# A change to a kernel

A Trainium2 kernel in raw Bass. Each change is traced through the code before it is run; then its result is given, and at the end why.

## The inputs

From the reference program:

~~~python
D_MODEL = 1024
BATCH = 1
SEQ = 512
DEPTH = 1
DEC_BATCH = 8
DEC_SEQ = 4
PAST_LEN = 2048
PAGE_SIZE = 128
SSD_HEADS = 8
SSD_HEAD_DIM = 64
SSD_INNER = SSD_HEADS * SSD_HEAD_DIM
SSD_GROUPS = 2
SSD_STATE = 128
SSD_CONV = 4
SSD_CHUNK = 128
CONV_DIM = SSD_INNER + 2 * SSD_GROUPS * SSD_STATE
ATT_HEADS = 8
ATT_HEAD_DIM = 64
ATT_INNER = ATT_HEADS * ATT_HEAD_DIM
IDX_HEADS = 8
IDX_DIM = 64
TOPK_MAX = 256
Q_BLOCK = 128
N_BUCKETS = 32
MAX_DISTANCE = 128
MEM_TOKENS = 256
MEM_HEADS = 4
MEM_HEAD_DIM = 128
MEM_INNER = MEM_HEADS * MEM_HEAD_DIM
PEER_HEADS = 8
PEER_KEYS = 128
PEER_EXPERTS = PEER_KEYS * PEER_KEYS
PEER_HALF = 128
PEER_QDIM = 2 * PEER_HALF
PEER_TOPK = 16
PEER_BLOCK = 128
MIX_WIDTH = SSD_INNER + ATT_INNER
IN_SPLITS = (SSD_INNER, CONV_DIM, SSD_HEADS, ATT_INNER, ATT_INNER, ATT_INNER, IDX_HEADS * IDX_DIM, IDX_DIM, IDX_HEADS)
IN_COLS = sum(IN_SPLITS)
ALPHA = (2.0 * DEPTH) ** 0.25
BETA = (8.0 * DEPTH) ** -0.25
LN_EPS = 1e-5
~~~

The reference program's inputs, by name, type and shape:

~~~text
x_prompt: float32 [1, 512, 1024]
mem_prompt: float32 [1, 256, 1024]
x_sample: float32 [8, 4, 1024]
cache_k: float32 [161, 128, 8, 64]
cache_v: float32 [161, 128, 8, 64]
cache_kidx: float32 [161, 128, 64]
cache_mem_k: float32 [8, 256, 4, 128]
cache_mem_v: float32 [8, 256, 4, 128]
state_ssm: float32 [8, 8, 64, 128]
state_conv: float32 [8, 3, 1024]
page_table: int32 [8, 16]
w_in: float32 [1024, 3664]
conv_w: float32 [4, 1024]
conv_b: float32 [1024]
dt_bias: float32 [8]
a_log: float32 [8]
d_skip: float32 [8]
ssd_norm_w: float32 [512]
rel_bias: float32 [32, 8]
w_out: float32 [1024, 1024]
ln1_g: float32 [1024]
ln1_b: float32 [1024]
w_cq: float32 [1024, 512]
w_ck: float32 [1024, 512]
w_cv: float32 [1024, 512]
w_co: float32 [512, 1024]
ln2_g: float32 [1024]
ln2_b: float32 [1024]
peer_wq: float32 [1024, 2048]
peer_subkeys: float32 [8, 2, 128, 128]
peer_u: float32 [16384, 1024]
peer_v: float32 [16384, 1024]
ln3_g: float32 [1024]
ln3_b: float32 [1024]
~~~

## The kernel

This version passes the check below. Parts that the changes do not touch are left out, as marked.

~~~python
import itertools
from contextlib import ExitStack
import numpy as np
import concourse.bass as bass
from concourse import mybir
F32 = mybir.dt.float32
F32R = mybir.dt.float32r
I32 = mybir.dt.int32
U32 = mybir.dt.uint32
ALU = mybir.AluOpType
ACT = mybir.ActivationFunctionType
AX_X = mybir.AxisListType.X
P = 128
D = 1024
# ... lines 15 to 20 left out
STILE = NTILE - 1
# ... lines 22 to 29 left out
PH, NKEYS, TOPK = 8, 128, 16
# ... lines 31 to 63 left out
class Ctx:
# ... lines 65 to 71 left out
    def keep(self, stack, name, shape, side="left"):
        return stack.enter_context(self.nc.sbuf_tensor(name, shape, F32, side=side))
# ... lines 74 to 98 left out
def pick_rounds(c, link, sc, t, first, end):
    V, nk, last = c.nc.vector, (t + 1) * P, min(256, SEQ // 4) // 8
    for i in range(first, end):
# ... lines 102 to 105 left out
def load_kidx(c, eng, first, end, arrived):
    for n in range(first, min(end, NB * NPAGE)):
# ... lines 108 to 112 left out
def stage_front(c):
# ... lines 114 to 116 left out
    with ExitStack() as es:
        def sb(name, shape, dt=F32):
            return es.enter_context(nc.sbuf_tensor(name, shape, dt))
# ... lines 120 to 191 left out
        def slot(name):
# ... lines 193 to 195 left out
        with nc.Block() as block:
# ... lines 197 to 251 left out
            def _(pe):
                def take(name):
                    if at[name] >= 2:
                        pe.wait_ge(f["emptied"], at[name] - 1)
                    return slot(name)
# ... lines 257 to 343 left out
                def outputs(t):
# ... lines 345 to 359 left out
                    elif t:
# ... lines 361 to 469 left out
            def _(act):
# ... lines 471 to 476 left out
                def conv_input(j):
                    src = slot(("x", j, 0))
                    empty(("x", j, 0), [(convin_p[:, j, 3:3 + HALF], src[:, 0:HALF])])
                    src, n = slot(("x", j, 1)), SEQ - HALF
# ... lines 481 to 490 left out
                def gate(t):
# ... lines 492 to 495 left out
                    nc.scalar.activation(z[0:n, t], slot(("z", t))[0:n], ACT.Silu).then_inc(f["emptied"], 1)
                def value(t):
                    empty(("v", t), [(c.v[0:rows(t), t], slot(("v", t))[0:rows(t)])])
                def halves(kind, j, dst):
                    for q in range(2):
                        empty((kind, j, q), [(dst[:, q * HALF:(q + 1) * HALF], slot((kind, j, q))[:, 0:HALF])])
                def memory(j):
# ... lines 503 to 506 left out
                    empty(("mem", j), [(c.mkT[:, j] if j < MH else mvT[:, j % 2], slot(("mem", j))[:, 0:MEM])])
                def memory_rows(j):
                    dst = (mko if j < MH else c.mv)[:, :, (j % MH) * P:(j % MH + 1) * P]
                    empty(("memrow", j), [(dst, slot(("memrow", j))[:, 0:MEM].rearrange("p (m n) -> p m n", m=2))])
                def conv_rows(i):
                    empty(("crow", i), [(crow[:, i * 512:(i + 1) * 512], slot(("crow", i))[0:NROWS])])
                def key_rows(j):
# ... lines 514 to 516 left out
                    empty(("krow", j), [(krow[0:n, j % 3], slot(("krow", j))[0:n])])
# ... lines 518 to 543 left out
                src = slot(("small",))
# ... lines 545 to 556 left out
                empty(("bias",), [(bias_row[:], slot(("bias",))[0:H, 0:3 * P])])
# ... lines 558 to 807 left out
def stage_attention(c):
# ... lines 809 to 812 left out
    NKC = PAST // 512
# ... lines 814 to 820 left out
    with ExitStack() as es:
        def sb(name, shape, dt=F32):
            return es.enter_context(nc.sbuf_tensor(name, shape, dt))
# ... lines 824 to 830 left out
        LS = sb("logitsS", [P, 2, NKEY])
# ... lines 832 to 868 left out
        def slot(n):
# ... lines 870 to 872 left out
        def unit(kind, i, b):
            return (kind * 2 * NST + i) * HB + b
        def used(i):
            return (z["log_mm"], i + 1 + i // NST) if i < 2 * NST else (v_used, i - 2 * NST + 1)
        def load_units(eng, parity, first, end):
            for n in range(first + parity, end, 2):
# ... lines 879 to 883 left out
                elif n >= 4:
                    eng.wait_ge(z["idx_mm"], 2 * (NKC + 1))
                for j in range(UP):
                    at = (g * HB + b) * NPAGE + q * UP + j
                    page = eng.value_load(pt[0:1, at:at + 1], min_val=0, max_val=src.shape[0] - 1)
                    eng.dma_start(slot(n)[:, j * 512:(j + 1) * 512],
# ... lines 890 to 892 left out
        with nc.Block() as block:
# ... lines 894 to 905 left out
            def _(pe):
# ... lines 907 to 985 left out
                def k_step(i):
# ... lines 987 to 998 left out
                    for b in range(HB):
                        pe.wait_ge(*arrived(unit(0, i, b)))
                    for k in range(4):
                        for b in range(HB):
                            kk = slot(unit(0, i, b)).rearrange("p (j k n) -> p k j n", j=UP, k=4)
# ... lines 1004 to 1022 left out
                def sample_masks(g):
# ... lines 1024 to 1029 left out
                    for q in range(NKC + 1):
                        n, part = g * (NKC + 1) + q, min(q, NKC - 1)
# ... lines 1032 to 1034 left out
                        nc.tensor.matmul(bank[((7, 3), (6, 5))[g][q % 2]][:, 0:w], exp_rows[part * NS:(part + 1) * NS, g],
                                         mskS[part * NS:(part + 1) * NS, at:at + w], start=True,
# ... lines 1037 to 1049 left out
                def v_step(i):
# ... lines 1051 to 1053 left out
                    for b in range(HB):
                        pe.wait_ge(*arrived(unit(1, i, b)))
                    for j in range(UP):
                        for b in range(HB):
                            ins = nc.tensor.matmul(bank[7 - g][b * HT:(b + 1) * HT, :],
                                                   PTS[:, q * UP + j, b * HT:(b + 1) * HT],
                                                   slot(unit(1, i, b))[:, j * 512:(j + 1) * 512],
# ... lines 1061 to 1200 left out
            def _(dve):
# ... lines 1202 to 1235 left out
                def last_rounds(first, end):
                    pick_rounds(c, link, c.sc_last[:], STILE - 1, first, end)
# ... lines 1238 to 1274 left out
                def sample_rounds(first, end):
                    for i in range(first, end):
# ... lines 1277 to 1309 left out
                def mask_logits(g):
                    for q in range(NKC + 1):
# ... lines 1312 to 1314 left out
                        part = LS[:, g, q * 512:q * 512 + w]
                        link(V.tensor_tensor_reduce(out=part, in0=part, in1=bank[((7, 3), (6, 5))[g][q % 2]][:, 0:w], scale=-1.0,
# ... lines 1317 to 1352 left out
def stage_mix_memory(c):
# ... lines 1354 to 1356 left out
    with ExitStack() as es:
        def sb(name, shape, dt=F32):
            return es.enter_context(nc.sbuf_tensor(name, shape, dt))
# ... lines 1360 to 1386 left out
        with nc.Block() as block:
# ... lines 1388 to 1554 left out
            def _(act):
                used = itertools.count(1)
                def sqrt(st, i, pre, done):
                    act.wait_ge(pre, i + 1)
                    nc.scalar.activation(st[0:rows(i), 14:15], st[0:rows(i), 14:15], ACT.Sqrt).then_inc(done, 1)
# ... lines 1560 to 1715 left out
class Router:
# ... lines 1717 to 1725 left out
    def part(self, x, found, head, res, part):
        V, link, b = self.V, self.link, self.c.route
        i16, gi = found
        i = head % BATCH
        if part == 0:
            self.top16(b.v16[:, 0], i16[:, i, 0], x[:, 0:NKEYS])
        elif part == 1:
            self.top16(b.v16[:, 1], i16[:, i, 1], x[:, NKEYS:2 * NKEYS])
            link(V.tensor_tensor(b.cand[:].rearrange("p (a b) -> p a b", a=TOPK),
                                 b.v16[:, 0].unsqueeze(2).to_broadcast([P, TOPK, TOPK]),
                                 b.v16[:, 1].unsqueeze(1).to_broadcast([P, TOPK, TOPK]), ALU.add))
        else:
            self.top16(res[:, 2, head * TOPK:(head + 1) * TOPK], gi[:, i], b.cand[:])
    def head(self, x, found, head, res):
        for part in range(3):
            self.part(x, found, head, res, part)
    def convert(self, found, n):
        V, link, b = self.V, self.link, self.c.route
        i16, gi = found
        link(V.tensor_scalar(b.ab[:, 0:n, 0], gi[:, 0:n], 4, None, ALU.logical_shift_right))
        link(V.tensor_scalar(b.ab[:, 0:n, 1], gi[:, 0:n], TOPK - 1, None, ALU.bitwise_and))
        link(V.tensor_copy(b.abf[:, 0:n], b.ab[:, 0:n]))
        link(V.tensor_copy(b.i16f[:, 0:n], i16[:, 0:n]))
    def pick(self, head, res):
        V, link, b, i = self.V, self.link, self.c.route, head % BATCH
        link(V.tensor_tensor(b.eq[:].rearrange("p q s n -> p (q s) n"),
                             b.abf[:, i].rearrange("p q s -> p (q s)").unsqueeze(2).to_broadcast([P, 2 * TOPK, TOPK]),
                             self.c.iota[:, 0:TOPK].unsqueeze(1).to_broadcast([P, 2 * TOPK, TOPK]), ALU.is_equal))
        link(V.tensor_tensor(b.eq[:], b.eq[:], b.i16f[:, i].unsqueeze(2).to_broadcast([P, 2, TOPK, TOPK]), ALU.mult))
        link(V.reduce_sum(res[:, 0:2, head * TOPK:(head + 1) * TOPK], b.eq[:], AX_X))
    def rows_of(self, res, first, n, out):
        V, link, b, s = self.V, self.link, self.c.route, slice(first, first + n)
        link(V.scalar_tensor_tensor(b.idf[:, 0:n], res[:, 1, s], float(NKEYS), res[:, 0, s], ALU.mult, ALU.add))
        src = b.idf[:, 0:n]
        link(V.tensor_copy(out, src.rearrange("p (g s) -> p g s", s=GS) if n == 64 else src), self.c.ids_ready)
class RouteBuffers:
    def __init__(self, c, stack):
        def sb(name, shape, dt=F32):
            return stack.enter_context(c.nc.sbuf_tensor(name, shape, dt))
        self.v16, self.cand = sb("v16", [P, 2, TOPK]), sb("cand", [P, TOPK * TOPK])
        self.first, self.second, self.sample = ((sb("i16_" + n, [P, k, 2, TOPK], U32), sb("gi_" + n, [P, k, TOPK], U32))
                                                for n, k in (("first", BATCH), ("second", BATCH), ("sample", 2)))
        self.ab, self.abf = sb("ab", [P, BATCH, 2, TOPK], U32), sb("abf", [P, BATCH, 2, TOPK])
        self.i16f, self.eq = sb("i16f", [P, BATCH, 2, TOPK]), sb("eq", [P, 2, TOPK, TOPK])
        self.res = c.vecs[:, 0:3 * PH * TOPK].rearrange("p (q n) -> p q n", q=3)
        self.idf = c.vecs[:, 3 * PH * TOPK:3 * PH * TOPK + 64]
        self.SS = sb("S_sample", [P, 2, 2 * NKEYS])
BATCH = 4
ROUTED = 7
GS = 4
NG = NKEYS // GS
GR = GS + 1
def score_programs(c, room):
    nc, A, bank = c.nc, c.A, c.bank
    NJ = 2 * PH
# ... lines 1781 to 1784 left out
    part = [room[:, end - n:end] for n, end in zip(sizes, ends)]
    wq = part[0].rearrange("p (i k n) -> p i k n", i=RING, k=KD)
    sk = part[1].rearrange("p (j n) -> p j n", j=NJ)
    qp = part[2].rearrange("p (i n) -> p i n", i=2)
    S0 = part[3]
    SS = c.route.SS
# ... lines 1791 to 1825 left out
            pe.wait_ge(wq_in[j % RING], 16 * (j // RING + 1))
            if j >= 2:
                pe.wait_ge(q_ev, j - 1)
            for q in range(2):
                for k in range(KD):
                    ins = nc.tensor.matmul(c.pair(j % 2)[:, q], wq[:, j % RING, k],
                                           c.hT[:, k, q * HALF:(q + 1) * HALF],
                                           start=k == 0, stop=k == KD - 1)
            ins.then_inc(q_mm, 1)
            if j:
                scores(j - 1)
        scores(NJ - 1)
    def act_scores(act):
        def scores(j):
            act.wait_ge(s_mm, j + 1)
            if j == 2 * ROUTED:
                act.wait_ge(h_split, 2 * KD)
            quarter = slice(j // 2 % 4 * NS, (j // 2 % 4 + 1) * NS)
            dst, i = (S0, j) if j < 2 * ROUTED else (c.S0_last, j - 2 * ROUTED)
            nc.scalar.activation(dst[:, i * NKEYS:(i + 1) * NKEYS], bank[4 + j % 2][:, 0:P], ACT.Copy)
            nc.scalar.activation(SS[quarter, j // 8, (j % 2) * NKEYS:(j % 2 + 1) * NKEYS],
                                 bank[6 + j % 2][quarter, 0:P], ACT.Copy).then_inc(s_ev, 1)
            nc.scalar.activation(S[:, :, j * NKEYS:(j + 1) * NKEYS],
                                 bank[4 + j % 2][:, P:STILE * P].rearrange("p (t n) -> p t n", t=STILE - 1),
                                 ACT.Copy).then_inc(s_ev, 1)
        for j in range(NJ):
            act.wait_ge(q_mm, j + 1)
            if j >= 2:
                act.wait_ge(s_mm, j - 1)
            nc.scalar.activation(qp[:, j % 2].rearrange("p (c t) -> p c t", c=2), c.pair(j % 2),
                                 ACT.Copy).then_inc(q_ev, 1)
            if j:
                scores(j - 1)
        for n in range(AHEAD):
            act.wait_ge(c.u_in[n], 16)
            nc.scalar.activation(uH[:, n], u[:, n], ACT.Copy).then_inc(c.u_hi, 1)
        scores(NJ - 1)
    def dve_scores(dve):
        V = nc.vector
        for k in range(KD):
            V.tensor_copy(hH[:, k], c.hT[:, k, P:SEQ]).then_inc(h_split, 1)
            dve.wait_ge(h_split, 2 * k + 1)
            V.tensor_tensor(hL[:, k], c.hT[:, k, P:SEQ], hH[:, k].bitcast(F32), ALU.subtract).then_inc(h_split, 1)
        dve.wait_ge(h_split, 2 * KD)
        b = c.route
        router = Router(c, dve, Link(dve, d_own))
        for h in range(ROUTED):
            dve.wait_ge(s_ev, 4 * (h + 1))
            keys = slice(h * 2 * NKEYS, (h + 1) * 2 * NKEYS)
            router.head(S0[:, keys], b.first, h, c.res0)
            router.head(S[:, 0, keys], b.second, h, b.res)
            if h == BATCH - 1:
                router.convert(b.first, BATCH)
                for i in range(BATCH):
                    router.pick(i, c.res0)
                router.rows_of(c.res0, 0, 64, c.ids[:, 0:NG // 2, 0:GS])
                router.convert(b.second, BATCH)
                for i in range(BATCH):
                    router.pick(i, b.res)
                router.head(SS[:, 0], b.sample, 0, c.resS)
        dve.wait_ge(s_ev, 4 * PH)
    return pool_scores, sp_scores, pe_scores, act_scores, dve_scores
TB = 32
NTB = (SEQ - P) // TB
ND = SEQ - P
GCOL = GS * ND
UNIT = 4
U_STEP = 4
# ... lines 1894 to 1900 stand in the diff
AHEAD = 3
RH = 4
RB = 3
RG = 5
PUNIT = P // UNIT
GATE_LEAD = 2
DOT_LAG = 6
RA = 3
BY_DVE = UNIT // 2
STORES = 4
NDOT = NG * GR
def at(r, step, base):
    return base if r is None else r * step + base
def dot_at(k):
    return (k // GS, k % GS) if k < NG * GS else (k - NG * GS, GS)
def gather_u(c, pool, k):
    g, s = dot_at(k)
    pool.wait_ge(c.ids_ready, 1 + min(k // 64, 2))
    if k >= RG:
        pool.wait_ge(c.dot_done, k - RG + 1)
    c.nc.gpsimd.indirect_dma_start(c.ug[:, k % RG], None, c.A["u_rows"].rearrange("j i d -> (j i) d"),
                                   bass.IndirectOffsetOnAxis(ap=c.ids[:, g, s:s + 1], axis=0)
                                   ).then_inc(c.ug_in[k % RG], 16)
def low_u(c, n):
    for d in (slice(0, KD // 2), slice(KD // 2, KD)):
        ins = c.nc.gpsimd.tensor_tensor(c.uL[:, n % RU, d], c.u[:, n % RAW, d],
                                        c.uH[:, n % RU, d].bitcast(F32), ALU.subtract)
    ins.then_inc(c.u_split, 1)
def stage_activate(c):
    nc, A, bank = c.nc, c.A, c.bank
    S, hH, hL = c.S, c.hH, c.hL
    with ExitStack() as es:
        def sb(name, shape, dt=F32):
            return es.enter_context(nc.sbuf_tensor(name, shape, dt))
        u, uH, uL = c.u, c.uH, c.uL
        u_in, u_hi, u_split = c.u_in, c.u_hi, c.u_split
        a = c.acts
        slot_ij = c.bcol[:].rearrange("p b n -> p (b n)").rearrange("p (u q t) -> p u q t", u=PUNIT, q=2)
        slot_g = [c.tri, c.low]
        b = c.route
        gsum = sb("gsum", [P, PH])
        hot = c.hT[:].rearrange("p k n -> p (k n)")[:, 0:RH * 2 * UNIT * P].rearrange("p (r t n) -> p r t n", r=RH, n=P)
        G = sb("Gtile", [P, 2, NKEYS, TB])
        u_mm, u_act, g_mm, g_ev = (c.sem(n) for n in ("u_mm", "u_act", "g_mm", "g_ev"))
        a_stored, G_stored = c.a_stored, [c.sem(f"G_stored{i}") for i in range(2)]
        d_own, hot_ready, gated, distance = c.sem("act_dve"), c.sem("hot_ready"), c.sem("hot_gated"), c.sem("hot_distance")
        g_pre, g_exp, res_ready, res_mm, slots_ready = (c.sem("r_" + n) for n in (
            "g_pre", "g_exp", "res", "res_mm", "slots"))
        BUNIT = TB // UNIT
        NUNIT = ND // UNIT
        pool_scores, sp_scores, pe_scores, act_scores, dve_scores = score_programs(
            c, G[:].rearrange("p a j t -> p (a j t)"))
# ... lines 1953 to 1959 stand in the diff
            n = LEAD
# ... lines 1961 to 1969 stand in the diff
                            n += 1
# ... lines 1971 to 1991 stand in the diff
                n += 1
                for _ in range(more):
                    dot(k)
                    k += 1
                flush(i)
                if i == 0:
                    gates_out(STILE)
                if i == 1:
                    tile_gates(STILE)
            assert n == NKEYS and k == NDOT
        def unit_of(p, st, i):
            return ((p - 1) * TSTEP + st) * U_STEP + i
        def nothing(*_):
            return None
        with nc.Block() as block:
            @block.sync
            def _(sp):
                sp_scores(sp)
                def columns(n):
# ... lines 2011 to 2017 stand in the diff
                for i in range(2):
                    sp.wait_ge(G_stored[i], 16 * STORES * (NTB // 2))
                for i in range(RA):
                    sp.wait_ge(a_stored[i], 16 * len(range(i, GS, RA)))
                sp.dma_start(c.G_group[0], A["gates"][0]).then_inc(c.G_in[0], 16)
                sp.dma_start(c.a_group[0], A["acts"][0:GS].rearrange("j p t -> p j t")).then_inc(c.G_in[0], 16)
            @block.gpsimd
            def _(pool):
                pool_scores(pool)
                def columns(n):
                    n += AHEAD
                    if n < NKEYS:
                        pool.wait_ge(u_hi, n + 1)
                        low_u(c, n)
# ... lines 2032 to 2038 stand in the diff
                def high_u(n):
                    act.wait_ge(u_in[n % RAW], 16 * (n // RAW) + 16)
                    if n >= RU:
                        act.wait_ge(u_mm, n - RU + 1)
                    nc.scalar.activation(uH[:, n % RU], u[:, n % RAW], ACT.Copy).then_inc(u_hi, 1)
                def columns(n):
                    if n + AHEAD < NKEYS:
                        high_u(n + AHEAD)
                    act.wait_ge(u_mm, n + 1)
                    if n >= RA:
                        act.wait_ge(a_stored[n % RA], 16 * (n // RA))
                    nc.scalar.activation(a[:, n % RA], column[n % 4][:, 0:ND], ACT.Gelu_apprx_tanh).then_inc(u_act, 1)
                    act.wait_ge(u_act, n + 1)
                    act.dma_start(A["acts"][n], a[:, n % RA]).then_inc(a_stored[n % RA], 16)
                def gates_out(p):
                    act.wait_ge(g_pre, p + 1)
# ... lines 2055 to 2060 stand in the diff
                                         bank[5][:, 0:2 * P].rearrange("p (q u t) -> p q u t", q=2, t=UNIT),
                                         ACT.Copy).then_inc(slots_ready, 1)
                def evict(n):
                    act.wait_ge(g_mm, n + 1)
                    blk, j = n // BUNIT, n % BUNIT
                    if j == 0 and blk >= 2:
                        act.wait_ge(G_stored[blk % 2], 16 * STORES * (blk // 2))
                    nc.scalar.activation(G[:, blk % 2, :, j * UNIT:(j + 1) * UNIT],
                                         bank[2 + n % RB].rearrange("p (j t) -> p j t", t=UNIT),
                                         ACT.Copy).then_inc(g_ev, 1)
                def store(blk, i):
                    if i == 0:
                        act.wait_ge(g_ev, (blk + 1) * BUNIT)
                    part = slice(i * (NG // STORES), (i + 1) * (NG // STORES))
                    act.dma_start(A["gates"][part, :, blk * (GS * TB):(blk + 1) * (GS * TB)].rearrange("g p n -> p g n"),
                                  G[:, blk % 2].rearrange("p (g j) t -> p g (j t)", j=GS)[:, part]
                                  ).then_inc(G_stored[blk % 2], 16)
                def gate(p, n):
                    k, h = n % PUNIT, n % RH
                    act.wait_ge(slots_ready, p)
                    if n >= RH:
                        act.wait_ge(g_mm, n - RH + 1)
                    for q in range(BY_DVE, UNIT):
                        ins = nc.scalar.activation(hot[:, h, UNIT + q], c.iota[:], ACT.Abs,
                                                   bias=slot_ij[:, k, 1, q:q + 1], scale=-1.0)
                    ins.then_inc(distance, 1)
                    act.wait_ge(hot_ready, n + 1)
                    for q in range(BY_DVE):
                        nc.scalar.activation(hot[:, h, UNIT + q], hot[:, h, UNIT + q], ACT.Copy,
                                             scale=slot_g[0][:, k * UNIT + q:k * UNIT + q + 1])
                    act.wait_ge(distance, n + 1)
                    for q in range(BY_DVE, UNIT):
                        m = k * UNIT + q
                        ins = nc.scalar.activation(hot[:, h, UNIT + q], hot[:, h, UNIT + q], ACT.Relu,
                                                   bias=slot_g[0][:, m:m + 1], scale=slot_g[1][:, m:m + 1])
                    ins.then_inc(gated, 1)
                def unit(p, st, i):
                    n = unit_of(p, st, i)
                    j = n % PUNIT
                    if n:
                        evict(n - 1)
                    if n >= BUNIT and n % BUNIT < STORES:
                        store(n // BUNIT - 1, n % BUNIT)
                    for k in range(j + GATE_LEAD if j else 0, min(j + GATE_LEAD + 1, PUNIT)):
                        gate(p, n - j + k)
                def flush(i):
                    if i == 0:
# ... lines 2108 to 2114 stand in the diff
                V = nc.vector
                link = Link(dve, d_own)
                router = Router(c, dve, link)
                def dot(k):
                    g, s = dot_at(k)
                    dve.wait_ge(c.ug_in[k % RG], 16 * (k // RG + 1))
                    if k == NG * GS:
                        dve.wait_ge(c.h_rep, 48)
                    if k:
                        dve.wait_ge(c.dot_done, k)
                    V.tensor_tensor_reduce(out=c.ug[:, k % RG], in0=c.ug[:, k % RG], in1=c.h[:, STILE if s == GS else 0],
                                           scale=1.0, scalar=0.0, op0=ALU.mult, op1=ALU.add,
                                           accum_out=c.dot[:, g, s:s + 1]).then_inc(c.dot_done, 1)
                def tile_pre(p):
                    gm = gates_of(p).rearrange("p (h s) -> p h s", s=TOPK)
                    n = gm.shape[1]
                    link(V.reduce_max(gsum[:, 0:n], gm, AX_X))
                    link(V.tensor_tensor(gm, gm, gsum[:, 0:n].unsqueeze(2).to_broadcast([P, n, TOPK]),
                                         ALU.subtract), g_pre)
                def tile_gates(p):
                    gm = gates_of(p).rearrange("p (h s) -> p h s", s=TOPK)
                    n = gm.shape[1]
                    dve.wait_ge(g_exp, p + 1)
                    link(V.reduce_sum(gsum[:, 0:n], gm, AX_X))
                    link(V.reciprocal(gsum[:, 0:n], gsum[:, 0:n]))
                    link(V.tensor_tensor(gm, gm, gsum[:, 0:n].unsqueeze(2).to_broadcast([P, n, TOPK]),
                                         ALU.mult), res_ready)
                def unit(p, st, i):
                    n = unit_of(p, st, i)
                    j = n % PUNIT
                    if j == 0:
                        dve.wait_ge(slots_ready, p)
                    if n >= RH:
                        dve.wait_ge(g_mm, n - RH + 1)
                    made = UNIT + BY_DVE
                    V.tensor_tensor(hot[:, n % RH, 0:made], c.iota[:].unsqueeze(1).to_broadcast([P, made, P]),
                                    slot_ij[:, j].rearrange("p q t -> p (q t)")[:, 0:made].unsqueeze(2)
                                    .to_broadcast([P, made, P]), ALU.is_equal).then_inc(hot_ready, 1)
                def scores_of(t, h):
                    return c.S0_last if t == 0 else S[:, t - 1, h * 2 * NKEYS:(h + 1) * 2 * NKEYS]
                def rest_of_first(i):
                    if i < 3:
                        router.part(scores_of(0, ROUTED), b.first, ROUTED, c.res0, i)
                    elif i == 3:
                        router.convert(b.first, BATCH)
                    elif i < 8:
                        router.pick(i, c.res0)
                    else:
                        router.rows_of(c.res0, 64, 64, c.ids[:, NG // 2:NG, 0:GS])
                def rest_of_second(i):
                    if i < 3:
                        router.part(scores_of(1, ROUTED), b.second, ROUTED, b.res, i)
                    elif i == 3:
                        router.convert(b.second, BATCH)
                    else:
                        router.pick(i, b.res)
                def rest_of_sample(i):
                    if i < 3:
                        router.part(b.SS[:, 1], b.sample, 1, c.resS, i)
                    elif i == 3:
                        router.convert(b.sample, 2)
                    elif i < 6:
# ... lines 2177 to 2206 stand in the diff
                    dot(dots)
                    dots += 1
                def spare_dot():
                    if dots < places - 1:
                        next_dot()
                def dots_late(k):
                    nonlocal places
# ... lines 2214 to 2220 stand in the diff
                dve.wait_ge(res_ready, STILE + 1)
            @block.tensor
            def _(pe):
                pe_scores(pe)
                def columns(n):
                    pe.wait_ge(u_split, n + 1)
                    if n >= 4:
                        pe.wait_ge(u_act, n - 3)
                    parts = [(w, x, d) for d in range(KD) for w, x in ((uH, hH), (uH, hL), (uL, hH))]
                    for m, (w, x, d) in enumerate(parts):
# ... lines 2231 to 2238 stand in the diff
                def unit(p, st, i):
                    n = unit_of(p, st, i)
                    pe.wait_ge(gated, n + 1)
                    if n >= RB:
                        pe.wait_ge(g_ev, n - RB + 1)
                    for q in range(UNIT):
# ... lines 2245 to 2251 stand in the diff
    with ExitStack() as es:
        def sb(name, shape, dt=F32):
            return es.enter_context(nc.sbuf_tensor(name, shape, dt))
        vH, vL = sb("vH", [P, GS, D], F32R), sb("vL", [P, GS, D], F32R)
        v_rest, G_rest, a_rest = sb("v_rest", [P, GS - 2, D]), sb("G_rest", [P, GCOL]), sb("a_rest", [P, GS, ND])
        v = c.v_raw + [v_rest[:, j] for j in range(GS - 2)]
        G, a = [c.G_group[0], G_rest[:]], [c.a_group[0], a_rest[:]]
        wf = sb("wf", [P, 2, ND])
        wH, wL = sb("wH", [P, GS, ND], F32R), sb("wL", [P, GS, ND], F32R)
        vg = sb("v_gather", [P, GR, D])
        idx = sb("idx_now", [P, 2, GR], U32)
        gact, gw, wnow = sb("gather_act", [P, NG, GR]), sb("gather_w", [P, NG, GR]), sb("w_now", [P, 2, GR])
        y0, yS = sb("y_first", [P, D]), sb("y_sample", [P, D])
        resid, out = sb("resid3", [P, D]), sb("yout", [P, NTILE, D])
        st, gb = sb("mv3", [P, 16]), sb("ln3", [P, 2, D])
        fin = {n: c.sem("fin_" + n) for n in ("gb", "tile", "sample", "pre", "sqrt", "out", "store")}
        f_own = c.sem("fin_dve")
        d_own = c.sem("exp_dve")
        v_in, G_in = c.v_in, c.G_in
        vg_in = [c.sem(f"vg_in{s}", True) for s in range(GR)]
        w_done, v_split, w_full, w_hi = c.sem("w_done"), c.sem("v_split"), c.sem("w_full"), c.sem("w_hi")
        v_hi, v_mm = c.sem("v_hi"), c.sem("v_mm")
        idx_now, idx_seen = c.sem("idx_now"), c.sem("idx_seen")
        gelu_done, acc0, accS, w_taken = c.sem("gelu_done"), c.sem("acc_first"), c.sem("acc_sample"), c.sem("w_taken")
        g_own = c.sem("gather_w")
        def loop(eng, body):
            body(None, 0)
            body(None, 1)
            with eng.Fori(0, NG // 2 - 2) as r:
                for p in range(2):
                    body(r, 2 + p)
            body(None, NG - 2)
            body(None, NG - 1)
        with nc.Block() as block:
            @block.sync
            def _(sp):
                for j in range(2, GS):
                    sp.dma_start(v[j], A["v_rows"][j]).then_inc(v_in[j], 16)
                for i in range(RA):
                    sp.wait_ge(c.a_stored[i], 16 * len(range(i, NKEYS, RA)))
                def body(r, b):
                    if r is None and b == 0:
                        return
                    g, p = at(r, 2, b), b % 2
                    sp.wait_ge(w_done, g * GS + GS)
                    sp.dma_start(G[p], A["gates"][g] if r is None else
                                 A["gates"][bass.ds(g, 1)].rearrange("a p n -> p (a n)")).then_inc(G_in[p], 16)
                    src = A["acts"][g * GS:(g + 1) * GS] if r is None else A["acts"][bass.ds(g * GS, GS)]
                    sp.dma_start(a[p], src.rearrange("j p t -> p j t")).then_inc(G_in[p], 16)
                    for j in range(GS):
                        n = g * GS + j
                        sp.wait_ge(v_split, n + 1)
                        src = A["v_rows"][n:n + 1] if r is None else A["v_rows"][bass.ds(n, 1)]
                        sp.dma_start(v[j], src.rearrange("a p n -> p (a n)")).then_inc(v_in[j], 16)
                    if r is None and b == 1:
                        sp.dma_start(gb[:], A["ln3"].to_broadcast([P, 2, D])).then_inc(fin["gb"], 16)
                loop(sp, body)
                for i, t in enumerate(FINAL):
                    sp.wait_ge(fin["out"], i + 1)
                    dst = A["y_p"][t * P:(t + 1) * P] if t < STILE else A["y_s"]
                    sp.dma_start(dst, out[0:rows(t), t]).then_inc(fin["store"], 16)
                sp.wait_ge(fin["store"], 16 * NTILE)
            @block.gpsimd
            def _(pool):
                v_table = A["v_rows"].rearrange("j i d -> (j i) d")
                ids = c.ids[:].rearrange("p g s -> p (g s)")
                def gather(p, s):
                    nc.gpsimd.indirect_dma_start(vg[:, s], None, v_table, bass.IndirectOffsetOnAxis(
# ... lines 2320 to 2344 left out
            def _(act):
                def body(r, b):
                    g = at(r, 2, b)
                    for j in range(GS):
# ... lines 2349 to 2352 left out
                        if r is None and (b, j) == (0, 0):
                            nc.scalar.activation(gact[:], c.dot[:], ACT.Gelu_apprx_tanh).then_inc(gelu_done, 1)
# ... lines 2355 to 2357 left out
                for i, t in enumerate(FINAL):
                    n = rows(t)
                    act.wait_ge(fin["pre"], i + 1)
                    nc.scalar.activation(st[0:n, 14:15], st[0:n, 14:15], ACT.Sqrt).then_inc(fin["sqrt"], 1)
            @block.vector
            def _(dve):
# ... lines 2364 to 2397 left out
                def body(r, b):
                    g, p = at(r, 2, b), b % 2
                    first = r is None and b == 0
                    for j in range(GS):
# ... lines 2402 to 2404 left out
                        elif not first:
                            split(r, b - 1, GS - 1)
                        if first and j == GS - 1:
                            gather_weights()
                        if j == (GS - 1 if first else 0):
# ... lines 2410 to 2412 left out
                        if not first:
                            add(r, b, j)
                    for s in range(0 if first else GS, GR):
# ... lines 2416 to 2420 left out
                for i, t in enumerate(FINAL):
# ... lines 2422 to 2424 left out
                    elif t < STILE:
# ... lines 2426 to 2433 left out
                    layer_norm(c, link, resid, st, n, gb, out[:, t], fin["pre"], fin["sqrt"], i + 1, fin["out"])
# ... lines 2435 to 2469 left out
def build(nc, A, upto=99, dump=None):
    c = Ctx(nc, A)
    with c.stack, ExitStack() as right:
# ... lines 2473 to 2517 left out
        c.res0, c.resS = c.keep(c.stack, "res_first", [P, 3, PH * TOPK]), c.keep(c.stack, "res_sample", [P, 3, 2 * TOPK])
        c.ids, c.dot = c.stack.enter_context(nc.sbuf_tensor("gather_ids", [P, NG, GR], U32)), c.keep(c.stack, "dots", [P, NG, GR])
# ... lines 2520 to 2522 left out
        c.S = c.keep(c.stack, "S", [P, STILE - 1, 2 * PH * NKEYS])
# ... lines 2524 to 2529 left out
        with ExitStack() as routed:
            c.route = RouteBuffers(c, routed)
            c.hH = routed.enter_context(nc.sbuf_tensor("hH", [P, KD, ND], F32R))
            c.hL = routed.enter_context(nc.sbuf_tensor("hL", [P, KD, ND], F32R))
            c.S0_last = c.hT[:].rearrange("p k n -> p (k n)")[:, KD * NT - 2 * NKEYS:KD * NT]
            c.ug = c.keep(routed, "u_gather", [P, RG, D])
            c.ug_in = [c.sem(f"ug_in{i}", True) for i in range(RG)]
            c.u = c.keep(routed, "u_raw", [P, RAW, KD, P])
            c.uH, c.uL = (routed.enter_context(nc.sbuf_tensor(n, [P, RU, KD, P], F32R)) for n in ("uH", "uL"))
# ... lines 2539 to 2595 left out
def layouts(x):
# ... lines 2597 to 2606 left out
    out = {
# ... lines 2608 to 2633 left out
        "wq_blk": chunks(x["peer_wq"]).reshape(P, KD, 2 * PH, P).transpose(2, 0, 1, 3),
        "subkeysT": x["peer_subkeys"].reshape(2 * PH, NKEYS, P).transpose(2, 0, 1),
# ... lines 2636 to 2652 left out
def kernel(**inputs):
# ... lines 2654 to 2662 left out
    A["gates"] = nc.dram_tensor("gate_table", [NG, P, GCOL], F32, kind="Internal").ap()
# ... lines 2664 to 2667 left out
~~~

## The check

Each version is built for the chip and then run in the instruction-level simulator with its race detector on. The run must end, and the outputs must be finite and agree with the reference within bounds. A version can fail by a data race, a semaphore race, a deadlock, NaN or inf, wrong values, a read of memory that it has not written, or a refusal by the build. The simulator fills memory that was never written with NaN and refuses most reads of bytes that still belong to an earlier tile. The race detector takes semaphore waits and drains, with what follows from them, as order. Queue order serves between TensorE's matmuls and transposes, except in the row-tile case below; on another engine it does not order a compute instruction's write after an earlier compute instruction's read, whatever the distance. It also counts as data races, when nothing orders them, two engines on one PSUM bank and 32-partition quadrant, reads included; two matmuls from different row tiles of one tiling mode into one bank and quadrant; and two Pool instructions in which different Q7 cores both read or both write the same 16 partitions, the cores being counted from each operand's start partition. A wait on an engine's compute instruction covers its earlier compute instructions. Most reads of SBUF or PSUM bytes last written under another tensor's name are refused, padding included.

## Change 1, to the kernel above

~~~diff
--- before.py
+++ after.py
@@ -1894,7 +1894,7 @@
 TSTEP = P // (UNIT * U_STEP)
 LEAD = 4
 STEP_COLS = ((2, 1) * 4, (5, 5, 5, 5, 5, 5, 4, 4), (5,) * 8, (4, 3) * 4)
-STEP_DOTS = ((1, 1, 1, 0, 0, 2, 2, 2), (6,) * 7 + (5,), (7, 6, 6, 6) * 2, (6,) * 8)
+STEP_DOTS = ((1, 1, 1, 0, 0, 2, 2, 2), (6,) * 5 + (5, 5, 7), (6,) * 7 + (8,), (6,) * 8)
 TAIL_DOTS = (2, 1, 1, 1, 1, 0)
 RAW = 3
 RU = 4
@@ -1953,7 +1953,7 @@
         column = [bank[i] for i in (0, 1, 6, 7)]
         def gates_of(p):
             return c.res0[:, 2] if p == 0 else b.res[:, 2] if p < STILE else c.resS[:, 2]
-        def steps(columns, dot, tile_pre, gates_out, tile_gates, slots_in, unit, route, flush):
+        def steps(columns, dot, tile_pre, gates_out, tile_gates, slots_out, slots_in, unit, route, flush):
             n = k = 0
             for n in range(LEAD):
                 columns(n)
@@ -1961,9 +1961,11 @@
             for p in range(STILE):
                 for st in range(TSTEP):
                     nc_, nd = STEP_COLS[p][st], STEP_DOTS[p][st]
-                    routed, gates = st == (0 if p else 5), st == (0 if p else 7)
-                    if routed:
-                        tile_pre(p)
+                    next_tile = st == TSTEP - 1 and p + 1 < STILE
+                    if p == 0 and st == 5:
+                        tile_pre(0)
+                    if next_tile:
+                        tile_pre(p + 1)
                     for i in range(max(U_STEP, nc_, nd)):
                         if i < nc_:
                             columns(n)
@@ -1971,21 +1973,22 @@
                         if i < nd:
                             dot(k)
                             k += 1
-                        if routed and i == 0:
-                            gates_out(p)
-                        if gates and i == 1:
-                            tile_gates(p)
-                        if st == 0 and i == 4 and p:
+                        if p == 0 and (st, i) == (5, 0):
+                            gates_out(0)
+                        if p == 0 and (st, i) == (6, 1):
+                            tile_gates(0)
+                        if next_tile and i == 0:
+                            gates_out(p + 1)
+                        if next_tile and i == 2:
+                            tile_gates(p + 1)
+                        if next_tile and i == 3:
+                            slots_out(p + 1)
+                        if p and (st, i) == (0, 0):
                             slots_in(p)
-                        if st and i < U_STEP:
+                        if i < U_STEP:
                             if p:
                                 unit(p, st, i)
                             route(p, st, i)
-                    if st == 0:
-                        for i in range(U_STEP):
-                            route(p, st, i)
-                        for i in range(U_STEP if p else 0):
-                            unit(p, st, i)
             tile_pre(STILE)
             for i, more in enumerate(TAIL_DOTS):
                 columns(n)
@@ -2011,7 +2014,7 @@
                     if n >= RAW:
                         sp.wait_ge(u_split, n - RAW + 1)
                         sp.dma_start(u[:, n % RAW], A["uT"][n]).then_inc(u_in[n % RAW], 16)
-                steps(columns, *[nothing] * 8)
+                steps(columns, *[nothing] * 9)
                 sp.wait_ge(res_ready, STILE)
                 for j in range(2):
                     sp.dma_start(c.v_raw[j], A["v_rows"][j]).then_inc(c.v_in[j], 16)
@@ -2032,7 +2035,7 @@
                 def dot(k):
                     if k + 2 < NDOT:
                         gather_u(c, pool, k + 2)
-                steps(columns, dot, *[nothing] * 7)
+                steps(columns, dot, *[nothing] * 8)
             @block.scalar
             def _(act):
                 act_scores(act)
@@ -2055,6 +2058,9 @@
                     nc.scalar.activation(gates_of(p), gates_of(p), ACT.Exp).then_inc(g_exp, 1)
                 def slots_in(p):
                     act.wait_ge(res_mm, p)
+                    if p > 1:
+                        act.wait_ge(hot_ready, PUNIT * (p - 1))
+                        act.wait_ge(gated, PUNIT * (p - 1))
                     nc.scalar.activation(slot_g[0][:], bank[5][:, 2 * P:3 * P], ACT.Copy)
                     nc.scalar.activation(slot_g[1][:], bank[5][:, 2 * P:3 * P], ACT.Copy, scale=-1.0)
                     nc.scalar.activation(slot_ij.rearrange("p u q t -> p q u t"),
@@ -2108,7 +2114,7 @@
                         evict(NUNIT - 1)
                     if i < STORES:
                         store(NTB - 1, i)
-                steps(columns, nothing, nothing, gates_out, nothing, slots_in, unit, nothing, flush)
+                steps(columns, nothing, nothing, gates_out, nothing, nothing, slots_in, unit, nothing, flush)
             @block.vector
             def _(dve):
                 dve_scores(dve)
@@ -2177,30 +2183,34 @@
                         router.pick(i - 4, c.resS)
                     elif i == 6:
                         router.rows_of(c.resS, 0, 2 * TOPK, c.ids[:, :, GS])
+                def rest_of_tile(p, k):
+                    if k < 12:
+                        h, part = k // 3, k % 3
+                    elif k == 12 or k == 29:
+                        spare_dot()
+                        router.convert(b.first, BATCH)
+                        return
+                    else:
+                        h, part = BATCH + (k - 13) // 4, (k - 13) % 4
+                    if k > 29:
+                        router.pick(BATCH + k - 30, b.res)
+                    elif part == 3:
+                        router.pick(h - BATCH, b.res)
+                    else:
+                        router.part(scores_of(p + 1, h), b.first, h, b.res, part)
                 def route(p, st, i):
                     if p == 0:
                         slot = st * U_STEP + i
-                        for k in range(slot * 17 // 32, (slot + 1) * 17 // 32):
+                        for k in range(min(17, slot * 17 // 26), min(17, (slot + 1) * 17 // 26)):
                             rest_of_first(k) if k < 9 else rest_of_second(k - 9)
                     elif p == STILE - 1:
                         rest_of_sample(st * U_STEP + i)
                     else:
-                        if st == 0 and i == 2:
-                            dve.wait_ge(res_mm, p)
-                        if i < 3:
-                            router.part(scores_of(p + 1, st), b.first, st, b.res, i)
-                        elif st % BATCH == BATCH - 1:
-                            spare_dot()
-                            router.convert(b.first, BATCH)
-                            if st == PH - 1:
-                                for h in range(BATCH, PH):
-                                    spare_dot()
-                                    router.pick(h, b.res)
-                                spare_dot()
-                        elif st >= BATCH:
-                            router.pick(st - BATCH, b.res)
-                        if st == PH - 1 and i == 2:
-                            router.pick(BATCH - 1, b.res)
+                        slot = st * U_STEP + i
+                        for k in range(min(34, slot * 34 // 28), min(34, (slot + 1) * 34 // 28)):
+                            if k == 2:
+                                dve.wait_ge(res_mm, p)
+                            rest_of_tile(p, k)
                 places = dots = 0
                 def next_dot():
                     nonlocal dots
@@ -2214,7 +2224,7 @@
                     places = k + 1
                     while dots + DOT_LAG <= k:
                         next_dot()
-                steps(nothing, dots_late, tile_pre, nothing, tile_gates, nothing, unit, route, nothing)
+                steps(nothing, dots_late, tile_pre, nothing, tile_gates, nothing, nothing, unit, route, nothing)
                 while dots < NDOT:
                     next_dot()
                 dve.wait_ge(c.dot_done, NDOT)
@@ -2231,8 +2241,10 @@
                         ins = nc.tensor.matmul(column[n % 4][:, 0:ND], w[:, n % RU, d], x[:, d], start=m == 0,
                                                stop=m == len(parts) - 1)
                     ins.then_inc(u_mm, 1)
-                def slots_in(p):
+                def slots_out(p):
                     pe.wait_ge(res_ready, p + 1)
+                    if p > 1:
+                        pe.wait_ge(slots_ready, p - 1)
                     for q in range(3):
                         ins = nc.tensor.transpose(bank[5][:, q * P:(q + 1) * P], b.res[:, q], c.ident[:])
                     ins.then_inc(res_mm, 1)
@@ -2245,7 +2257,7 @@
                         ins = nc.tensor.matmul(bank[2 + n % RB].rearrange("p (j t) -> p t j", t=UNIT)[:, q],
                                                hot[:, n % RH, q], hot[:, n % RH, UNIT + q], start=True, stop=True)
                     ins.then_inc(g_mm, 1)
-                steps(columns, nothing, nothing, nothing, nothing, slots_in, unit, nothing, nothing)
+                steps(columns, nothing, nothing, nothing, nothing, slots_out, nothing, unit, nothing, nothing)
 FINAL = (0, 1, STILE, 2, 3)
 def stage_experts(c):
     nc, A, bank = c.nc, c.A, c.bank
~~~

### Trace

1. Hunks in order.
- `STEP_DOTS`: rows 1 and 2 change.
- `steps`: gains a `slots_out` argument. Softmax and transposes of tile p+1 move into step 7 of tile p. `slots_in(p)` moves to (st 0, i 0). Step 0 no longer postpones route and unit.
- SP and Pool: one more `nothing` each.
- ACT `slots_in`: waits on `hot_ready` and `gated` for p > 1.
- ACT `steps` call changes.
- DVE: new `rest_of_tile`, and `route` compressed to 26 or 28 slots. Touches b.first, b.res, v16, cand.
- DVE `steps` call changes.
- PE: `slots_in` becomes `slots_out`, with a `slots_ready` wait, on bank 5 and `res_mm`.

2. Arity. The signature has ten callables. SP passes 1+9 and Pool 2+8. ACT has gates_out at 4, slots_in at 7, unit at 8, flush at 10. DVE has dots_late 2, tile_pre 3, tile_gates 5, unit 8, route 9. PE has slots_out 6 and unit 8. All match.

3. Totals. Dots: 9 + (30+17=47) + (42+8=50) + 48 = 154, tail 6, giving 160 = 32·5 = `NDOT`. Columns: 4+12+38+40+28 = 122, tail 6, giving 128. The assertion holds.

4. Is the next tile's routing complete before `tile_pre(p+1)` at slot 28? For p = 0, slot 25 takes k = 16 (26·17//26 = 17), so all 17 are issued. `rest_of_first` ends with k = 8 at slot 13, before `tile_pre(0)` at slot 20. For p = 1 and 2, slot 27 ends at 28·34//28 = 34. Slots 28 to 31 are empty, so nothing on DVE writes b.res while ACT runs Exp. Complete.

5. Items of `rest_of_tile`. k 0..11: heads 0..3, three parts each. k 12: convert. k 13..28: heads 4..7, parts 0..2, then pick 0..3. k 29: convert. k 30..33: picks 4..7. Batch slot is head % 4. Picks 0..3 read abf and i16f from the first convert, untouched until k 29, while i16/gi are refilled by heads 4..7 after that convert. `scores_of(p + 1, h)` reads S index 1 or 2 of three. All 8 heads are covered for values and both indices.

6. Can b.res be overwritten before PE has transposed it? The first write to res is k = 2 (part 2). Slot 2 gives 68//28 = 2 to 102//28 = 3, so k = 2 occurs there, after `dve.wait_ge(res_mm, p)`. `slots_out(p)` brings `res_mm` to p. Parts 0 and 1 write v16, i16, cand and the scores, not b.res. That wait closes it.

7. Bank 5. PE writes it at (7,3), ACT reads it at (0,0). For tile 2, PE waits `slots_ready` 1, given by the last activation of `slots_in(1)`; tile 3 waits for 2. For tile 1 the earlier score reads of bank 5 by ACT precede `s_ev` 32; DVE waits for `4 * PH` = 32 before this stage, and PE follows through `res_ready` 2. Units use banks 2 to 4, columns 0, 1, 6, 7. No collision.

8. slot_ij and slot_g refill. Readers of tile p-1 are DVE units and ACT gates. `slots_in(2)` waits `hot_ready` 32 and `gated` 32, `slots_in(3)` 64 and 64. `hot_ready` is one per DVE unit, and `gated` is on the last Relu of a gate, covering the Abs and Copy before it. DVE cannot exceed 32(p-1), since its j = 0 unit waits `slots_ready` p. New readers wait `slots_ready` p. Bytes are ordered both ways.

9. Deadlock around (7,0)..(7,3)? DVE `tile_gates` at (7,2) needs `g_exp` from ACT at (7,0). Before that, ACT's unit (6,3), j = 27, does gate j = 29 and needs hot 29. DVE makes it at unit (7,1), just before (7,2). ACT's unit (7,0) needs hot 30, after `tile_gates`, but lies after ACT's `gates_out`. DVE unit 29 needs `g_mm` 26, PE unit 25 at (6,1), before any PE stop. PE's `slots_out` at (7,3) needs `tile_gates`, and a `slots_ready` count that ACT gave at (0,0). ACT's unit (7,3) evicts j = 30, PE unit (7,2), issued before PE's stop. No cycle.

10. At (0,0): ACT needs `res_mm` p from PE (7,3), and hot/gated counts from units issued in the previous step. DVE unit 0 then waits for ACT. PE's unit (7,3) needs gate j = 31, issued by ACT at (7,1), and `g_ev` through j = 28, evicted at (7,1). Forward only.

11. Pool's dot ring. Pool place k gathers k+2 and needs `dot_done` k-2; DVE runs six places late, and most spare dots are gone. PE column n needs Pool's call n-3.
- Tile 1 at (7,0): call n-3 is at (6,1), behind place 44, needing dots through 41. DVE at (7,2), place 51, has issued through 45.
- Tile 2 at (7,0): call at (6,2), behind place 93, needing dot 90. DVE at place 100 has issued through 94.
- Tile 2's start: call at (7,1), behind place 49, needing 46. DVE at place 56 has issued through 50.
- Tile 3's start: call at (7,2), behind place 99, needing 96. DVE at place 106 has issued through 100.
- An ordinary DVE unit needs PE a whole step back, less strict.
The remaining spare dots ask for a gather Pool issued about seven places earlier. The tail starts at place 154 as before. The ring stays open.

12. ids. Gather 64 comes at place 62 in tile 2; `rows_of` ran in tile 0. Gather 128 comes at place 126, tile 3 step 3; the sample's `rows_of` is item 6, (1,2). In time.

13. gsum hazards. If `link(..., res_ready)` did not also count d_own (Link's body is left out), could `tile_pre(1)` overwrite gsum while the multiply of `tile_gates(0)` reads it? After `tile_gates(0)` at (6,1), slot 25's route issues linked pick k = 16, whose completion covers the multiply. `tile_pre` to `tile_gates` goes through `g_exp`. Later tiles have many linked ops between. Covered under that reading too.

14. SP's v_raw loads after `res_ready` 4: the aliasing lines are left out. Every DVE routing read of S tile 3 precedes `tile_gates(3)` as before, and sample routing still follows it. No S read moved behind it.

15. Hot moved earlier in tile 1. Its bytes are hT columns 0..4095. Old hT score reads finished before `s_ev` 32; S0_last routing in tile 0 precedes DVE units, and ACT gates wait `slots_ready` 1 behind it. Ordered.

16. No fault was found. The riskiest access is ACT's refill of slot_ij beside DVE's reads, closed by `act.wait_ge(hot_ready, PUNIT * (p - 1))`; the tightest progress chain is step 9, clearing by one unit. The forecast is a pass, with some risk left in unseen lines.

Verdict before the run: it passes the check (chance of passing: 85 in 100).

### Result

The version passed the check. It also gave the right result on a Trainium2 chip.

## Why change 1 passed

A near version deadlocked:

~~~text
DeadlockException: Deadlock detected!
simulate(): machine quiescent with 12 timeline(s) still parked — deadlock:
  Core 0: ACT waits for DVE, DVE waits for ACT.
  The program has branches, so an instruction said to be still to come may never run.
  Core 0: ACT is stuck at I-13418 (Activation, kernel.py:2095): hot_ready (Sem147) is 30 and must be >= 31. DVE I-16151 (TensorTensor, kernel.py:2156) would add 1, but comes 4 instructions after I-16144, where DVE is stuck; 65 more instructions would add to it.
[cut]
~~~

From that version to this one:

~~~diff
--- before.py
+++ after.py
@@ -1978,5 +1978,5 @@
                         if p == 0 and (st, i) == (6, 1):
                             tile_gates(0)
-                        if next_tile and i == 1:
+                        if next_tile and i == 0:
                             gates_out(p + 1)
                         if next_tile and i == 2:
~~~

The most fragile place is step 7 of a tile with units, where ACT and DVE wait on each other. `if next_tile and i == 0:` makes ACT issue `gates_out(p + 1)` before its unit (7,0). That unit is n = 28 in the first unit tile. It runs gate 30, which waits for `hot_ready` 31. DVE makes that hot tile in its unit (7,2), but only after `tile_gates` at `i == 2`, whose first act is `dve.wait_ge(g_exp, p + 1)`. The Exp therefore has to precede gate 30 on ACT.

In the near version the call stands at `i == 1`. ACT's unit (7,0) then comes first and needs 31, while DVE has made only units 0 to 29. The message says this: `hot_ready` is 30 and must be >= 31, with the missing TensorTensor a few instructions past DVE's stuck one. The message does not name what DVE waits for; likely `g_exp`.

At `i == 0` the nearest earlier ACT unit, (6,3), needs only `hot_ready` 30. DVE's unit (7,1) supplies it before the `g_exp` wait. The deciding rule comes from the code: each engine runs its own stream in order, and the waits may not form a cycle.

The trace in hindsight. The forecast was right. Step 9 decided it: it placed ACT's need for hot 30 after `gates_out` and DVE's making of it after `tile_gates`, exactly the pair that the near version inverts. Recounted: 122 + 6 = 128 columns, 154 + 6 = 160 dots, the route slots, the 30 against 31 of step 9, and the ring positions of step 11. Step 13 rests on the unprinted body of `Link`, and step 14 on the unprinted aliasing of `v_raw`. The clean simulator run settles both doubts for the checker. On the chip only a right result is reported, which does not prove every ordering there.

To carry over. When a stage shared by several engine streams is moved inside an interleaved loop, list for each engine what it issues just before its new wait, including work done ahead such as `GATE_LEAD`. Then check that the other engine produces that count before its own wait in the same step.
